# A change to a kernel

A Trainium2 kernel in raw Bass. Each change is traced through the code before it is run; then its result is given, and at the end why.

## The inputs

From the reference program:

~~~python
D_MODEL = 1024
BATCH = 1
SEQ = 2048
DEPTH = 1
MEM_LEN = 256
SB_HEADS = 4
SB_HEAD_DIM = 128
SB_WIDTH = SB_HEADS * SB_HEAD_DIM
Q_BLOCK = 128
POOL_WINDOWS = (2, 4, 8, 16)
POOL_GROUPS = 4
POOL_GROUP_DIM = 128
POOL_WIDTH = POOL_GROUPS * POOL_GROUP_DIM
LRU_BLOCKS = 8
LRU_BLOCK_DIM = 64
LRU_WIDTH = LRU_BLOCKS * LRU_BLOCK_DIM
CONV_WIDTH = 4
LRU_C = 8.0
XA_HEADS = 4
XA_HEAD_DIM = 128
XA_WIDTH = XA_HEADS * XA_HEAD_DIM
N_BRANCH = 4
BRANCH_WIDTH = 512
DN_ALPHA = (2 * DEPTH) ** 0.25
DN_BETA = (8 * DEPTH) ** -0.25
LN_EPS = 1e-5
SPLIT_SIZES = (SB_WIDTH, SB_WIDTH, SB_WIDTH, SB_WIDTH, POOL_WIDTH, POOL_WIDTH, LRU_WIDTH, LRU_WIDTH, XA_WIDTH, XA_WIDTH, N_BRANCH * D_MODEL)
IN_WIDTH = 10 * 512 + N_BRANCH * D_MODEL
kernel_name = 'hybrid_stickbreak_pool_rglru_memxattn'
_drawn_inputs = setup_inputs
def setup_inputs(seed: int = 0) -> dict:
    key = jax.random.key(seed)
    ks = jax.random.split(key, 20)
    f32 = jnp.float32
    nrm = lambda k, shape, fan_in, mult=1.0: jax.random.normal(k, shape, f32) * (fan_in ** -0.5) * mult
    x = jax.random.normal(ks[0], (BATCH, SEQ, D_MODEL), f32)
    mem = jax.random.normal(ks[1], (BATCH, MEM_LEN, D_MODEL), f32)
    w_in = nrm(ks[2], (DEPTH, D_MODEL, IN_WIDTH), D_MODEL)
    w_pool = nrm(ks[3], (DEPTH, POOL_GROUPS, POOL_GROUP_DIM, POOL_GROUP_DIM), POOL_GROUP_DIM)
    pool_scale = 1.0 + 0.02 * jax.random.normal(ks[4], (DEPTH, POOL_WIDTH), f32)
    conv_w = nrm(ks[5], (DEPTH, CONV_WIDTH, LRU_WIDTH), CONV_WIDTH)
    conv_b = 0.01 * jax.random.normal(ks[6], (DEPTH, LRU_WIDTH), f32)
    w_rg = nrm(ks[7], (DEPTH, LRU_BLOCKS, LRU_BLOCK_DIM, LRU_BLOCK_DIM), LRU_BLOCK_DIM)
    b_rg = 0.01 * jax.random.normal(ks[8], (DEPTH, LRU_WIDTH), f32)
    w_ig = nrm(ks[9], (DEPTH, LRU_BLOCKS, LRU_BLOCK_DIM, LRU_BLOCK_DIM), LRU_BLOCK_DIM)
    b_ig = 0.01 * jax.random.normal(ks[10], (DEPTH, LRU_WIDTH), f32)
    a_c = jax.random.uniform(ks[11], (DEPTH, LRU_WIDTH), f32, minval=0.9, maxval=0.999)
    sig = a_c ** (1.0 / LRU_C)
    lru_L = jnp.log(sig) - jnp.log1p(-sig)
    w_mem_kv = nrm(ks[12], (DEPTH, D_MODEL, 2 * XA_WIDTH), D_MODEL)
    w_branch = nrm(ks[13], (DEPTH, N_BRANCH, BRANCH_WIDTH, D_MODEL), BRANCH_WIDTH, DN_BETA)
    w_out = nrm(ks[14], (DEPTH, D_MODEL, D_MODEL), D_MODEL, DN_BETA)
    ln_g = 1.0 + 0.02 * jax.random.normal(ks[15], (DEPTH, D_MODEL), f32)
    ln_b = 0.02 * jax.random.normal(ks[16], (DEPTH, D_MODEL), f32)
    return {'x': x, 'mem': mem, 'w_in': w_in, 'w_pool': w_pool, 'pool_scale': pool_scale,
            'conv_w': conv_w, 'conv_b': conv_b, 'w_rg': w_rg, 'b_rg': b_rg, 'w_ig': w_ig, 'b_ig': b_ig,
            'lru_L': lru_L, 'w_mem_kv': w_mem_kv, 'w_branch': w_branch, 'w_out': w_out,
            'ln_g': ln_g, 'ln_b': ln_b}
def setup_inputs(seed=0):
    import zlib
    import numpy as np
    out = dict(_drawn_inputs(seed))
    spreads = {}
    factors = {'mem': 6.048,
     'pool_scale': 200.0,
     'conv_b': 200.0,
     'b_rg': 200.0,
     'b_ig': 200.0,
     'w_mem_kv': 5.701,
     'ln_g': 23.431,
     'ln_b': 23.421,
     'conv_w': 25.984,
     'w_rg': 64.0,
     'w_ig': 37.592,
     'lru_L': 44.536}
    for name, (base, spread) in spreads.items():
        noise = np.random.default_rng([zlib.crc32(name.encode()), seed]).standard_normal(out[name].shape)
        drawn = base * np.exp(spread * noise) if base else spread * noise
        out[name] = __import__('jax').numpy.asarray(drawn.astype(out[name].dtype))
    for name, factor in factors.items():
        out[name] = (out[name] * factor).astype(out[name].dtype)
    return out
~~~

## The kernel

This version passes the check below. Parts that the changes do not touch are left out, as marked.

~~~python
from contextlib import ExitStack
import concourse.bass as bass
from concourse import mybir
F32 = mybir.dt.float32
F32R = mybir.dt.float32r
ALU = mybir.AluOpType
ACT = mybir.ActivationFunctionType
AX_X = mybir.AxisListType.X
P = 128
SEQ = 2048
D = 1024
MEM = 256
HALVES = 2
T = SEQ // HALVES
C = 512
NC = T // C
KD = D // P
HEADS = 4
KB = HEADS
NB = 4
FT = D // P
TB = T // P
SCALE = float(P) ** -0.5
LN_EPS = 1e-5
LRU_C = 8.0
ALPHA = 2.0 ** 0.25
TAPS = 4
XP = 4
# ... lines 29 to 40 left out
def wait_if(engine, semaphore, count):
    if not (isinstance(count, int) and count <= 0):
        engine.wait_ge(semaphore, count)
# ... lines 44 to 57 left out
def build(nc, xt, xrow, memt, w8, w4, wgate, wpool, prm, cst, ln_g, ln_b, out):
    with ExitStack() as ctx:
        base = (nc.sbuf_base + 31) // 32 * 32
        def at(name, offset, shape, dt=F32):
            return nc.alloc_sbuf_tensor_at(name, [P] + shape, dt, offset=base + offset)
        def sem(name):
            return ctx.enter_context(nc.semaphore(name))
        KIB = 1024
        XH = at("XH", 0, [KD, T], F32R)
        XL = at("XL", 32 * KIB, [KD, T], F32R)
        YH = at("YH", 64 * KIB, [KB, T], F32R)
        YL = at("YL", 80 * KIB, [KB, T], F32R)
        RAW = [at(f"RAW{i}", (96 + 4 * i) * KIB, [KD, P]) for i in range(2)]
        WH = [at(f"WH{i}", (104 + 4 * i) * KIB, [KD, P], F32R) for i in range(2)]
# ... lines 72 to 75 left out
        R1, R2, RC = 132 * KIB, 164 * KIB, 204 * KIB
# ... lines 77 to 81 left out
        PRM = at("PRM", RC + 2304, [KB, P_ALL])
        GP = at("GP", RC + 2464, [P_ALL])
        HSTATE = at("HSTATE", RC + 2528, [KB])
        LHALO = at("LHALO", RC + 2560, [KB, 4])
# ... lines 86 to 92 stand in the diff
        PHI = [at(f"PHI{i}", R1 + (8 + 2 * i) * KIB if i < 3 else R2 + 36 * KIB, [C], F32R) for i in range(4)]
        PLO = [at(f"PLO{i}", R1 + (14 + 2 * i) * KIB if i < 3 else R2 + 38 * KIB, [C], F32R) for i in range(4)]
        ARG = [at(f"ARG{i}", R1 + (20 + 2 * i) * KIB, [C]) for i in range(4)]
# ... lines 96 to 102 stand in the diff
        KL = at("KL", R2 + 16 * KIB, [SEQ], F32R)
# ... lines 104 to 111 stand in the diff
        PLH = at("PLH", p0, [T], F32R)
        PLL = at("PLL", p0 + 4 * KIB, [T], F32R)
        PG = at("PG", p0 + 8 * KIB, [T])
# ... lines 115 to 125 left out
        LA = at("LA", l0 + 20 * KIB, [T])
        LG = at("LG", R2 + (T + 8) * 4 + 8 * KIB, [T])
# ... lines 128 to 146 stand in the diff
        vm_keep = nc.dram_tensor("vm_keep", (HEADS, P, MEM // P * P), F32).ap()
        def bank(name):
            return ctx.enter_context(nc.psum_tensor(name, [P, C], F32))
        PJ = [[bank(f"PJ{p}{c}") for c in range(NC)] for p in range(2)]
        Z = [bank(f"Z{i}") for i in range(2)]
        ACC = bank("ACC")
# ... lines 153 to 158 stand in the diff
        pj_free = sem("pj_free")
        b_raw = [sem(f"b_raw{i}") for i in range(2)]
        b_hi, b_lo, branch_done = sem("b_hi"), sem("b_lo"), sem("branch_done")
        c_in, c_made = sem("c_in"), sem("c_made")
        m_in, m_hi, m_lo = sem("m_in"), sem("m_hi"), sem("m_lo")
        mk_hi, mk_kept = sem("mk_hi"), sem("mk_kept")
        x_in, x_hi, x_lo = [sem(f"x_in{i}") for i in range(XP)], sem("x_hi"), sem("x_lo")
        q_hi, k_hi, v_t, v_tr, v_blk = sem("q_hi"), sem("k_hi"), sem("v_t"), sem("v_tr"), sem("v_blk")
        sb_sig = sem("sb_sig")
        kv_back, kv_kept = sem("kv_back"), sem("kv_kept")
        z_done, e_step, p_done, p_masked = sem("z_done"), sem("e_step"), sem("p_done"), sem("p_masked")
        m_done, p_hi, p_lo = sem("m_done"), sem("p_hi"), sem("p_lo")
        acc_done, arg_done, w_done, w_masked = sem("acc_done"), sem("arg_done"), sem("w_done"), sem("w_masked")
        pv_done = sem("pv_done")
        y_f, y_hi, y_lo = sem("y_f"), sem("y_hi"), sem("y_lo")
        gate_sig, gated, merged = sem("gate_sig"), sem("gated"), sem("merged")
        pw_in, pw_hi, pw_lo = sem("pw_in"), sem("pw_hi"), sem("pw_lo")
        pu_step, pl_f, pl_hi, pl_lo = sem("pu_step"), sem("pl_f"), sem("pl_hi"), sem("pl_lo")
        p_sig, p_silu, mix_done = sem("p_sig"), sem("p_silu"), sem("mix_done")
        gw_in, gw_hi, gw_lo = sem("gw_in"), sem("gw_hi"), sem("gw_lo")
        lu_step, xc_hi, xc_lo, gates_done, l_act, l_dve = (sem("lu_step"), sem("xc_hi"), sem("xc_lo"),
                                                           sem("gates_done"), sem("l_act"), sem("l_dve"))
# ... lines 181 to 199 stand in the diff
        def _(sp):
            def w8_index(half, k):
                return MEM_TILES + k
            def load_w8(half, k, p):
                tile = first_tile(half, 0) + k
                sp.wait_ge(w_lo, tile - 1)
                sp.dma_start(RAW[p][:], w8[bass.ds(w8_index(half, k), 1)].rearrange("o p n -> (o p) n")
                             ).then_inc(w_raw[p], 16)
# ... lines 208 to 227 stand in the diff
                    at0 = (M0, M1, M2, M3)[n]
                    def pair_of_tiles(i, half=half):
                        for p in range(2):
                            load_w8(half, at0 + 2 * i + p, p)
                            f = 2 * i + p
                            wait_if(sp, b_lo, (half * NB + n) * FT + f - 1)
                            sp.dma_start(BRAW[p][:], w4[bass.ds(n * FT + f, 1)].rearrange("o p n -> (o p) n")
                                         ).then_inc(b_raw[p], 16)
                    each(sp, half == 0 and n == 0, FT // 2, pair_of_tiles)
                    if n < 3:
# ... lines 238 to 272 stand in the diff
                                                  start=(k == 0 and n == 0), stop=(k == KD - 1 and n == 2))
                mm.then_inc(tile_done, 1)
            pe.wait_ge(c_made, 5)
            pe.wait_ge(m_lo, 1)
            for h in range(HEADS):
                p = h % 2
                pe.wait_ge(w_lo, h + 1)
                if h >= 2:
                    pe.wait_ge(pj_free, h - 1)
# ... lines 282 to 297 left out
            def scores(half, h, s):
                s0 = half * HEADS * NS[0] + h * NS[half]
                c, b, a, first, end, diag = STEPS[half][s]
# ... lines 301 to 315 left out
            def attention(half, h):
# ... lines 317 to 327 left out
                for s in range(EARLY, ns + USE):
# ... lines 329 to 331 left out
                    if 0 <= r < ns:
                        c, b, a, first, end, diag = steps[r]
# ... lines 334 to 343 left out
                    if r >= 0:
                        c, b, a, first, end, diag = steps[r]
# ... lines 346 to 354 left out
                    if 0 <= r < ns:
                        c, b, a, first, end, diag = steps[r]
# ... lines 357 to 362 left out
            def merge_pair(half, n, i, behind=None):
                pair = (first_tile(half, (M0, M1, M2, M3)[n])) // 2 + i
                b0 = (half * NB + n) * FT
                for p in range(2):
# ... lines 367 to 377 left out
                    mm.then_inc(branch_done, 1)
            def merge(half, n, behind=None):
                if behind:
                    merge_pair(half, n, 0, behind)
# ... lines 382 to 391 stand in the diff
                        scores(half, h, s)
                    product(1, pair + 1)
# ... lines 394 to 457 left out
                            mm.then_inc(tr_done, 1)
                head(0)
# ... lines 460 to 477 stand in the diff
                act.add_instruction(mybir.InstLoadActFuncSet(
                    name=nc.get_next_instruction_name(), engine=mybir.EngineType.Activation,
                    act_func_set_id=number))
            def split_w(pair, p):
                act.wait_ge(w_raw[p], 16 * pair + 16)
# ... lines 483 to 488 stand in the diff
                    act.wait_ge(branch_done, 2 * pair + p - 1)
                nc.scalar.copy(BH[p][:], BRAW[p][:]).then_inc(b_hi, 1)
            act.wait_ge(c_in, 32)
            for dst, col, n in ((IDENT, C_ID, P), (SUFFIX, C_SUF, P), (CARRY, C_CAR, P), (DIAG, C_DIAG, P)):
                nc.scalar.copy(dst[:], CRAW[:, col:col + n]).then_inc(c_made, 1)
            nc.scalar.copy(COUNT[:].rearrange("p a b -> p (a b)"), CRAW[:, C_CNT:C_ALL]).then_inc(c_made, 1)
            act.wait_ge(small, 2)
            table(SET_EXP_TANH)
# ... lines 497 to 502 stand in the diff
                act.wait_ge(tile_done, h + 1)
                nc.scalar.copy(KMA[0][:, h, :], PJ[h % 2][0][:, 0:MEM]).then_inc(mk_hi, 1)
# ... lines 505 to 522 stand in the diff
                            nc.scalar.activation(GT[p][:, c * C:(c + 1) * C], PJ[p][c][:],
                                                 ACT.Sigmoid).then_inc(gate_sig, 1)
                        if not (last and n == NB - 1):
# ... lines 526 to 548 left out
            def attention(half, h):
# ... lines 550 to 552 left out
                for s in range(EARLY, ns + SUMS):
# ... lines 554 to 565 left out
                    if s == 5 and half == 0:
                        act.wait_ge(v_blk, 2 * (hh + 1))
                        for i, kk in enumerate((KH, KL)):
                            act.dma_start(k_keep[bass.ds(h, 1), i].rearrange("o p n -> (o p) n"),
                                          kk[:, 0:T].bitcast(F32)).then_inc(kv_kept, 16)
                        act.dma_start(v_keep[bass.ds(h, 1)].rearrange("o p n -> (o p) n"),
# ... lines 572 to 584 stand in the diff
                    pair = first_tile(half) // 2 + 2 * h
                    wait_if(act, pv_done, s0)
# ... lines 587 to 592 stand in the diff
                        act.dma_start(V[:, 0:TB, :].rearrange("p b d -> p (b d)"),
                                      v_keep[bass.ds(h, 1)].rearrange("o p n -> (o p) n")).then_inc(kv_back, 16)
                    act.wait_ge(tile_done, 2 * pair + 1)
                    for c in range(NC):
                        nc.scalar.mul(QH[:, c * C:(c + 1) * C], PJ[0][c][:], SCALE).then_inc(q_hi, 1)
                    split_w(pair + 1, 0)
                    act.wait_ge(tile_done, 2 * pair + 2)
                    for c in range(NC):
                        nc.scalar.copy(KH[:, half * T + c * C:half * T + (c + 1) * C], PJ[1][c][:]).then_inc(k_hi, 1)
                    split_w(pair + 1, 1)
                    table(SET_SIGMOID)
                    act.wait_ge(tile_done, 2 * pair + 3)
                    wait_if(act, y_lo, half * Y_HALF + NC * h)
                    for c in range(NC):
                        nc.scalar.activation(SG[:, c * C:(c + 1) * C], PJ[0][c][:], ACT.Sigmoid).then_inc(sb_sig, 1)
                    table(SET_EXP_LN)
                    for s in range(EARLY):
                        softplus(half, h, s)
                    split_w(pair + 2, 0)
# ... lines 612 to 617 stand in the diff
                nc.scalar.copy(WPH[:], WPR[:]).then_inc(pw_hi, 1)
                for g in range(HEADS):
# ... lines 620 to 624 left out
                    nc.scalar.copy(PLH[:], PS[POOL_OUT[g]][:, HALO:]).then_inc(pl_hi, 1)
                    act.wait_ge(tile_done, 2 * pair + 2)
# ... lines 627 to 661 left out
                def head(h, half=half):
# ... lines 663 to 686 left out
                    act.wait_ge(tile_done, 2 * pair + 2)
                    act.wait_ge(y_lo, half * Y_HALF + (3 * KB + h) * NC)
                    for c in range(NC):
                        nc.scalar.activation(AG[:, c * C:(c + 1) * C], PJ[1][c][:], ACT.Sigmoid).then_inc(x_sig, 1)
                    split_w(pair + 1, 1)
# ... lines 692 to 713 stand in the diff
            def link(ins):
                chain[0] += 1
                ins.then_inc(small, 1)
                dve.wait_ge(small, chain[0])
            V_ = nc.vector
            def copy(dst, src):
                return V_.tensor_scalar(dst, src, 1.0, None, ALU.mult)
# ... lines 721 to 736 left out
            link(V_.tensor_scalar(acc, acc, -2.0 * LRU_C, None, ALU.mult))
            link(V_.tensor_scalar(e, L, 0.0, LRU_C, ALU.min, ALU.mult))
            link(V_.tensor_tensor(PRM[:, :, P_NSP], acc, e, ALU.add))
# ... lines 740 to 745 stand in the diff
                dve.wait_ge(mk_hi, h + 1)
                V_.tensor_tensor(KMA[1][:, h, :], PJ[h % 2][0][:, 0:MEM], KMA[0][:, h, :].bitcast(F32),
                                 ALU.subtract).then_inc(pj_free, 1)
# ... lines 749 to 766 stand in the diff
                dst = YH[:, h, s] if isinstance(h, int) else YH[:, bass.ds(h, 1), s].rearrange("p o n -> p (o n)")
                copy(dst, src).then_inc(y_hi, 1)
            def softplus(half, h, s):
                s0 = half * HEADS * NS[0] + h * NS[half]
                masked = (half * HEADS + h) * ND + sum(step[5] for step in STEPS[half][:s + 1])
                c, b, a, first, end, diag = STEPS[half][s]
# ... lines 773 to 785 left out
            def attention(half, h):
# ... lines 787 to 793 left out
                for s in range(EARLY, ns + USE):
                    r = s - SUMS
                    if 0 <= r < ns:
# ... lines 797 to 800 left out
                        V_.scalar_tensor_tensor(g, ACC[:, a:C], -1.0, g, ALU.mult, ALU.add).then_inc(arg_done, 1)
# ... lines 802 to 804 left out
                    if r >= 0 and steps[r][4]:
                        c = steps[r][0]
                        dve.wait_ge(pv_done, s0 + r + 1)
                        g = SG[:, c * C:(c + 1) * C]
# ... lines 809 to 823 stand in the diff
                        mm = V_.scalar_tensor_tensor(QL[:, s], PJ[0][c][:], SCALE, QH[:, s].bitcast(F32),
                                                     ALU.mult, ALU.subtract)
                    mm.then_inc(pj_free, 1)
# ... lines 827 to 830 left out
                    mm.then_inc(pj_free, 1)
# ... lines 832 to 846 left out
                for g in range(HEADS):
# ... lines 848 to 861 left out
                    cur, lo = PU, 0
# ... lines 863 to 950 left out
                def head(h, half=half):
# ... lines 952 to 982 left out
                    mm.then_inc(pj_free, 1)
                    for c in range(NC):
                        for m in range(MEM // P):
                            dve.wait_ge(tr_done, 2 * (NC * hh + c) + m + 1)
                            V_.tensor_copy(PT[c][:, m, :], BR[c][m][:]).then_inc(pt_done, 1)
                head(0)
                with dve.Fori(1, HEADS) as h:
                    head(h)
# ... lines 991 to 1025 stand in the diff
            def rest_w(pair, p):
                pool.wait_ge(w_hi, 2 * pair + p + 1)
                G_.tensor_tensor(WL[p][:], RAW[p][:], WH[p][:].bitcast(F32), ALU.subtract).then_inc(w_lo, 1)
            def rest_b(pair, p):
                pool.wait_ge(b_hi, 2 * pair + p + 1)
                G_.tensor_tensor(BL[p][:], BRAW[p][:], BH[p][:].bitcast(F32), ALU.subtract).then_inc(b_lo, 1)
            def rest_y(half, n, h, c, src):
                pool.wait_ge(y_hi, half * Y_HALF + (n * KB + h) * NC + c + 1)
                s = slice(c * C, (c + 1) * C)
                if isinstance(h, int):
                    hi, lo = YH[:, h, s], YL[:, h, s]
# ... lines 1037 to 1042 stand in the diff
                tile0 = first_tile(half, (M0, M1, M2, M3)[n])
                g0 = (half * NB + n) * FT
                def pair(i, last):
                    for p in range(2):
                        f = 2 * i + p
                        if not (last and n == NB - 1):
# ... lines 1049 to 1054 stand in the diff
                            MERGED[:, bass.ds(f, 1), :].rearrange("p o n -> p (o n)")
                        G_.tensor_tensor(d, d, GT[p][:], ALU.add).then_inc(merged, 1)
                rest_b(g0 // 2, 0)
                rest_b(g0 // 2, 1)
                if n == 0:
                    pool.wait_ge(pv_done, HEADS * (NS[0] + half * NS[1]))
                    G_.memset(MERGED[:], 0.0).then_inc(zeroed, 1)
                    pool.wait_ge(zeroed, half + 1)
# ... lines 1063 to 1072 left out
            def attention(half, h):
                steps, ns = STEPS[half], NS[half]
                s0 = half * HEADS * NS[0] + h * ns
                for s in range(EARLY, ns + USE):
                    r = s - SUMS
                    if 0 <= r < ns and steps[r][5]:
# ... lines 1079 to 1081 left out
                        G_.tensor_tensor(m, m, DIAG[:], ALU.mult).then_inc(w_masked, 1)
# ... lines 1083 to 1085 left out
                    if r >= 0 and steps[r][4]:
                        c = steps[r][0]
                        rest_y(half, 0, h, c, SG[:, c * C:(c + 1) * C])
# ... lines 1089 to 1097 stand in the diff
                    rest_w(pair + 1, 1)
                    for s in range(EARLY):
                        rest_p(half, h, s)
# ... lines 1101 to 1105 left out
                G_.tensor_tensor(WPL[:], WPR[:], WPH[:].bitcast(F32), ALU.subtract).then_inc(pw_lo, 1)
# ... lines 1107 to 1131 left out
                def head(h, half=half):
# ... lines 1133 to 1136 left out
                    rest_w(pair + 1, 1)
                head(0)
                with pool.Fori(1, HEADS) as h:
# ... lines 1140 to 1149 stand in the diff
    import numpy as np
    import concourse.bacc as bacc
    from concourse.bass_utils import run_bass_kernel_spmd
# ... lines 1153 to 1164 left out
    xt = x.reshape(HALVES, T, KD, P).transpose(0, 3, 2, 1)
# ... lines 1166 to 1192 left out
~~~

## The check

Each version is built for the chip and then run in the instruction-level simulator with its race detector on. The run must end, and the outputs must be finite and agree with the reference within bounds. A version can fail by a data race, a semaphore race, a deadlock, NaN or inf, wrong values, a read of memory that it has not written, or a refusal by the build. The simulator fills memory that was never written with NaN and refuses most reads of bytes that still belong to an earlier tile.

## Change 1, to the kernel above

~~~diff
--- before.py
+++ after.py
@@ -86,7 +86,7 @@
         PHALO = at("PHALO", RC + 2624, [KB, HALO])
         SM = at("SM", RC + 2880, [32])
         SM2 = at("SM2", RC + 3008, [64])
-        XRAW = at("XRAW", R1, [KD, T])
+        STATS = at("STATS", RC + 3264, [TB, 12])
         MERGED = at("MERGED", R1, [FT, T])
         E = [at(f"E{i}", R1 + 2 * i * KIB, [C]) for i in range(2)]
         PF = [at(f"PF{i}", R1 + (4 + 2 * i) * KIB, [C]) for i in range(2)]
@@ -96,7 +96,10 @@
         W = [at(f"W{i}", R1 + (28 + 2 * i) * KIB, [C]) for i in range(2)]
         VT = at("VT", R1 + 28 * KIB, [T])
         CRAW = at("CRAW", R1, [C_ALL])
-        MRAW = at("MRAW", R1 + 8 * KIB, [KD, MEM])
+        MRAW = at("MRAW", R1 + 4 * KIB, [KD, MEM])
+        MTH = at("MTH", R1 + 12 * KIB, [KD, MEM], F32R)
+        MTL = at("MTL", R1 + 20 * KIB, [KD, MEM], F32R)
+        XRAW = at("XRAW", R2, [KD, T])
         QH = at("QH", R2, [T], F32R)
         QL = at("QL", R2 + 4 * KIB, [T], F32R)
         KH = at("KH", R2 + 8 * KIB, [SEQ], F32R)
@@ -104,8 +107,6 @@
         V = at("V", R2 + 24 * KIB, [SEQ // P, P])
         SG = at("SG", R2 + 32 * KIB, [T])
         GT = [at(f"GT{i}", R2 + (32 + 4 * i) * KIB, [T]) for i in range(2)]
-        MTH = at("MTH", R2, [KD, MEM], F32R)
-        MTL = at("MTL", R2 + 8 * KIB, [KD, MEM], F32R)
         PU = at("PU", R2, [HALO + T])
         PS = [at(f"PS{i}", R2 + (i + 1) * (HALO + T) * 4, [HALO + T]) for i in range(2)]
         p0 = R2 + 3 * (HALO + T) * 4
@@ -128,19 +129,20 @@
         WGR = at("WGR", l0 + 24 * KIB, [2, P])
         WGH = at("WGH", l0 + 25 * KIB, [2, P], F32R)
         WGL = at("WGL", l0 + 26 * KIB, [2, P], F32R)
-        KMA = [at(f"KMA{i}", R2 + (16 + 4 * i) * KIB, [HEADS, MEM], F32R) for i in range(2)]
-        VMA = at("VMA", R2 + 24 * KIB, [HEADS, MEM // P, P])
+        KMA = [at(f"KMA{i}", (64 + 4 * i) * KIB, [HEADS, MEM], F32R) for i in range(2)]
+        VMA = at("VMA", 72 * KIB, [HEADS, MEM // P, P])
         KM = [at(f"KM{i}", R2 + (12 + i) * KIB, [MEM], F32R) for i in range(2)]
         VM = at("VM", R2 + 14 * KIB, [MEM // P, P])
         AG = at("AG", R2 + 8 * KIB, [T])
         PR = [at(f"PR{c}", R2 + (16 + 4 * c) * KIB, [C // P, MEM]) for c in range(NC)]
         PT = [at(f"PT{c}", R2 + (24 + 4 * c) * KIB, [MEM // P, C]) for c in range(NC)]
-        MH = [at(f"MH{i}", (64 + 4 * i) * KIB, [KD, P], F32R) for i in range(2)]
-        ML = [at(f"ML{i}", (80 + 4 * i) * KIB, [KD, P], F32R) for i in range(2)]
-        XIN = [at(f"XIN{i}", R2 + 4 * i * KIB, [D]) for i in range(2)]
-        RES = [at(f"RES{i}", R2 + (8 + 4 * i) * KIB, [D]) for i in range(2)]
-        LNG = at("LNG", R2 + 16 * KIB, [D])
-        LNB = at("LNB", R2 + 20 * KIB, [D])
+        MH = [at(f"MH{i}", (16 + 4 * i) * KIB, [KD, P], F32R) for i in range(2)]
+        ML = [at(f"ML{i}", (24 + 4 * i) * KIB, [KD, P], F32R) for i in range(2)]
+        LNG = at("LNG", 48 * KIB, [D])
+        LNB = at("LNB", 52 * KIB, [D])
+        WO = [[at("WO0H", R2, [KD, C], F32R), at("WO0L", R2 + 16 * KIB, [KD, C], F32R)],
+              [at("WO1H", 0, [KD, C], F32R), at("WO1L", 32 * KIB, [KD, C], F32R)]]
+        RES = [at(f"RES{t}", (64 + 4 * t) * KIB, [D]) for t in range(TB)]
         k_keep = nc.dram_tensor("k_keep", (HEADS, 2, P, T), F32).ap()
         v_keep = nc.dram_tensor("v_keep", (HEADS, P, TB * P), F32).ap()
         km_keep = nc.dram_tensor("km_keep", (HEADS, 2, P, MEM), F32).ap()
@@ -153,6 +155,7 @@
         OB = bank("OB")
         BR = [[Z[0], Z[1]], [ACC, OB]]
         ZB = [Z[0], Z[1], PJ[1][0], PJ[1][1]]
+        ROWS = PJ[0] + Z + PJ[1] + [ACC, OB]
         w_raw = [sem(f"w_raw{i}") for i in range(2)]
         w_hi, w_lo = sem("w_hi"), sem("w_lo")
         tile_done = sem("tile_done")
@@ -181,19 +184,21 @@
         km_back, vm_back, xq_hi, x_sig, x_silu = sem("km_back"), sem("vm_back"), sem("xq_hi"), sem("x_sig"), sem("x_silu")
         sc_done, mx_done, ex_done, nm_done = sem("sc_done"), sem("mx_done"), sem("ex_done"), sem("nm_done")
         tr_done, pt_done, xo_done = sem("tr_done"), sem("pt_done"), sem("xo_done")
-        wo_hi, wo_lo = sem("wo_hi"), sem("wo_lo")
+        part_done, part_free = sem("part_done"), sem("part_free")
         mt_hi, mt_lo = sem("mt_hi"), sem("mt_lo")
-        xr_in = [sem(f"xr_in{i}") for i in range(2)]
-        ln_in, res_step, std_done = sem("ln_in"), sem("res_step"), sem("std_done")
-        o_ready, o_out = sem("o_ready"), [sem(f"o_out{i}") for i in range(2)]
-        small, xc_f, l_var, xm_step, var_done, zeroed = (sem("small"), sem("xc_f"), sem("l_var"), sem("xm_step"),
-                                                         sem("var_done"), sem("zeroed"))
+        xr_in = [sem(f"xr_in{i}") for i in range(TB)]
+        ln_in, std_done = sem("ln_in"), sem("std_done")
+        o_ready, o_out = sem("o_ready"), sem("o_out")
+        small, xc_f, l_var, xm_step, var_done, zeroed, stat_done = (sem("small"), sem("xc_f"), sem("l_var"), sem("xm_step"),
+                                                         sem("var_done"), sem("zeroed"), sem("stat_done"))
         STEPS = [steps_of(h) for h in range(HALVES)]
         NS = [len(s) for s in STEPS]
         ND = NC * (C // P)
         def first_tile(half, phase=0):
             return MEM_TILES + half * PER_HALF + phase
         M0, POOL0, M1, LRU0, M2, XA0, M3, WO0 = 16, 24, 32, 40, 48, 56, 64, 72
+        PIECES = [(0, 6), (6, KD)]
+        SPLITS = 2 * TB + 1
         Y_HALF = NB * KB * NC
         block = ctx.enter_context(nc.Block())
         @block.sync
@@ -208,20 +213,20 @@
             sp.dma_start(CRAW[:], cst).then_inc(c_in, 16)
             sp.dma_start(PRM[:], prm).then_inc(c_in, 16)
             sp.dma_start(MRAW[:], memt).then_inc(m_in, 16)
+            def load_x(half, j):
+                k = slice(j * KD // XP, (j + 1) * KD // XP)
+                sp.dma_start(XRAW[:, k, :], xt[half, :, k, :]).then_inc(x_in[j], 16)
             for k in range(MEM_TILES):
                 if k >= 2:
                     sp.wait_ge(w_lo, k - 1)
                 sp.dma_start(RAW[k % 2][:], w8[k]).then_inc(w_raw[k % 2], 16)
+                if 1 <= k <= XP:
+                    load_x(0, k - 1)
             for half in range(HALVES):
-                if half == 0:
-                    sp.wait_ge(c_made, 5)
-                    sp.wait_ge(m_lo, 1)
-                else:
-                    sp.wait_ge(mt_lo, TB * half)
-                for j in range(XP):
-                    k = slice(j * KD // XP, (j + 1) * KD // XP)
-                    sp.dma_start(XRAW[:, k, :], xt[half, :, k, :]).then_inc(x_in[j], 16)
-                with sp.Fori(0, 2 * HEADS) as i:
+                first = 0
+                if half:
+                    first = 1
+                with sp.Fori(first, 2 * HEADS) as i:
                     for p in range(2):
                         load_w8(half, 2 * i + p, p)
                 for n in range(NB):
@@ -238,35 +243,39 @@
                         with sp.Fori(0, HEADS) as i:
                             for p in range(2):
                                 load_w8(half, at0 + FT + 2 * i + p, p)
-                with sp.Fori(0, FT // 2) as i:
-                    for p in range(2):
-                        load_w8(half, WO0 + 2 * i + p, p)
+                for k in range(6):
+                    load_w8(half, WO0 + k, k % 2)
                 sp.wait_ge(y_lo, (half + 1) * Y_HALF)
-                sp.wait_ge(xo_done, (half + 1) * HEADS * NC)
-                sp.wait_ge(y_hi, (half + 1) * Y_HALF)
+                sp.wait_ge(branch_done, (half + 1) * NB * FT)
+                for t in range(TB):
+                    g = half * TB + t
+                    sp.dma_start(RES[t][:], xrow[g * P:(g + 1) * P, :]).then_inc(xr_in[t], 16)
+                sp.wait_ge(tile_done, first_tile(half, WO0))
                 sp.dma_start(LNG[:], ln_g.rearrange("(o d) -> o d", o=1).partition_broadcast(P)).then_inc(ln_in, 16)
                 sp.dma_start(LNB[:], ln_b.rearrange("(o d) -> o d", o=1).partition_broadcast(P)).then_inc(ln_in, 16)
+                for k in range(6, FT):
+                    load_w8(half, WO0 + k, k % 2)
+                if half + 1 < HALVES:
+                    for k in range(2):
+                        load_w8(half + 1, k, k)
+                    sp.wait_ge(part_done, TB * (half + 1))
+                    for j in range(XP):
+                        load_x(half + 1, j)
                 for t in range(TB):
                     g = half * TB + t
-                    if t >= 2:
-                        sp.wait_ge(pj_free, first_tile(half, WO0) + t - 1)
-                    sp.dma_start(XIN[t % 2][:], xrow[g * P:(g + 1) * P, :]).then_inc(xr_in[t % 2], 16)
-                    if t >= 1:
-                        sp.wait_ge(o_ready, g)
-                        sp.dma_start(out[(g - 1) * P:g * P, :], RES[(t - 1) % 2][:]).then_inc(o_out[(t - 1) % 2], 16)
-                g = (half + 1) * TB
-                sp.wait_ge(o_ready, g)
-                sp.dma_start(out[(g - 1) * P:g * P, :], RES[(TB - 1) % 2][:]).then_inc(o_out[(TB - 1) % 2], 16)
-            for p in range(2):
-                sp.wait_ge(o_out[p], 16 * HALVES * TB // 2)
+                    sp.wait_ge(o_ready, g + 1)
+                    sp.dma_start(out[g * P:(g + 1) * P, :], RES[t][:]).then_inc(o_out, 16)
+            sp.wait_ge(o_out, 16 * HALVES * TB)
         @block.tensor
         def _(pe):
-            def product(p, pair, last=True):
+            def product(p, pair, x_parts=None):
                 tile = 2 * pair + p
                 pe.wait_ge(w_lo, tile + 1)
                 if not (isinstance(pair, int) and pair == 0):
                     pe.wait_ge(pj_free, tile - 1)
                 for k in range(KD):
+                    if x_parts is not None and k % (KD // XP) == 0:
+                        pe.wait_ge(x_lo, x_parts + k // (KD // XP) + 1)
                     for n, (w, x) in enumerate(((WH, XH), (WH, XL), (WL, XH))):
                         for c in range(NC):
                             mm = nc.tensor.matmul(PJ[p][c][:], w[p][:, k, :], x[:, k, c * C:(c + 1) * C],
@@ -382,10 +391,9 @@
                 with pe.Fori(1 if behind else 0, FT // 2) as i:
                     merge_pair(half, n, i)
             for half in range(HALVES):
-                pe.wait_ge(x_lo, XP * (half + 1))
                 def head(h, half=half):
                     pair = first_tile(half) // 2 + 2 * h
-                    product(0, pair)
+                    product(0, pair, x_parts=XP * half)
                     product(1, pair)
                     product(0, pair + 1)
                     for s in range(EARLY):
@@ -460,18 +468,25 @@
                 with pe.Fori(1, HEADS) as h:
                     head(h)
                 merge(half, 3, lambda: turned_use((half + 1) * HEADS))
-                pe.wait_ge(w_lo, first_tile(half, WO0) + FT)
-                for t in range(TB):
-                    g = half * TB + t
-                    tile = first_tile(half, WO0) + t
-                    pe.wait_ge(mt_lo, g + 1)
-                    pe.wait_ge(pj_free, tile - 1)
-                    for k in range(KD):
-                        for n, (m, w) in enumerate(((MH, XH), (MH, XL), (ML, XH))):
-                            for c in range(NC):
-                                mm = nc.tensor.matmul(PJ[t % 2][c][:], m[t % 2][:, k, :], w[:, k, c * C:(c + 1) * C],
+                tile0 = first_tile(half, WO0)
+                for part in range(2):
+                    pe.wait_ge(w_lo, tile0 + 4 * (part + 1))
+                    wo_h, wo_l = WO[part]
+                    for t in range(TB):
+                        split = half * SPLITS + part * TB + t + 2
+                        if part:
+                            pe.wait_ge(part_free, half * TB + t + 1)
+                        else:
+                            pe.wait_ge(pj_free, tile0 if t >= 4 else tile0 - 1)
+                        for k in range(KD):
+                            if k == 0 and part == 0 and t == 0:
+                                pe.wait_ge(mt_lo, split - 1)
+                            if k == (PIECES[1][0] if part == 0 and t == 0 else 0):
+                                pe.wait_ge(mt_lo, split)
+                            for n, (m, w) in enumerate(((MH, wo_h), (MH, wo_l), (ML, wo_h))):
+                                mm = nc.tensor.matmul(ROWS[t][:], m[t % 2][:, k, :], w[:, k, :],
                                                       start=(k == 0 and n == 0), stop=(k == KD - 1 and n == 2))
-                    mm.then_inc(tile_done, 1)
+                        mm.then_inc(tile_done if part else part_done, 1)
         @block.scalar
         def _(act):
             def table(number):
@@ -483,6 +498,10 @@
                 if not (isinstance(pair, int) and pair == 0):
                     act.wait_ge(tile_done, 2 * pair + p - 1)
                 nc.scalar.copy(WH[p][:], RAW[p][:]).then_inc(w_hi, 1)
+            def split_out(half, k):
+                tile0 = first_tile(half, WO0)
+                act.wait_ge(w_raw[k % 2], 8 * (tile0 + k - k % 2) + 16)
+                nc.scalar.copy(WO[k // 4][0][:, :, (k % 4) * P:(k % 4 + 1) * P], RAW[k % 2][:]).then_inc(w_hi, 1)
             def split_b(pair, p):
                 act.wait_ge(b_raw[p], 16 * pair + 16)
                 if not (isinstance(pair, int) and pair == 0):
@@ -497,6 +516,12 @@
             nc.scalar.activation(SM[:, KB:2 * KB], SM[:, 0:KB], ACT.Exp, scale=-1.0).then_inc(m_hi, 1)
             act.wait_ge(m_in, 16)
             nc.scalar.copy(MTH[:], MRAW[:]).then_inc(m_hi, 1)
+            def split_x(half, j):
+                k = slice(j * KD // XP, (j + 1) * KD // XP)
+                act.wait_ge(x_in[j], 16 * (half + 1))
+                if half:
+                    act.wait_ge(tile_done, first_tile(half))
+                nc.scalar.copy(XH[:, k, :], XRAW[:, k, :]).then_inc(x_hi, 1)
             split_w(0, 0)
             split_w(0, 1)
             for h in range(HEADS):
@@ -505,18 +530,23 @@
                 split_w(h // 2 + 1, h % 2)
             for h in range(HEADS):
                 split_w((HEADS + h) // 2 + 1, h % 2)
+                split_x(0, h)
             act.wait_ge(pj_free, MEM_TILES)
             for h in range(HEADS):
                 for i in range(2):
                     act.dma_start(km_keep[h, i], KMA[i][:, h, :].bitcast(F32)).then_inc(mk_kept, 16)
                 act.dma_start(vm_keep[h], VMA[:, h].rearrange("p m d -> p (m d)")).then_inc(mk_kept, 16)
-            act.wait_ge(mk_kept, 48 * HEADS)
             def merge(half, n):
                 tile0 = first_tile(half, (M0, M1, M2, M3)[n])
                 g0 = (half * NB + n) * FT
                 def pair(i, last):
                     for p in range(2):
                         f = 2 * i + p
+                        if last and n == NB - 1 and p:
+                            act.wait_ge(xo_done, (half + 1) * HEADS * NC)
+                            act.wait_ge(y_lo, (half + 1) * Y_HALF)
+                            for j in range(4):
+                                split_out(half, j)
                         act.wait_ge(tile_done, tile0 + f + 1)
                         wait_if(act, merged, g0 + f - 1)
                         for c in range(NC):
@@ -572,13 +602,8 @@
                                       V[:, 0:TB, :].rearrange("p b d -> p (b d)")).then_inc(kv_kept, 16)
             for half in range(HALVES):
                 if half:
-                    split_w(first_tile(half) // 2, 0)
-                    split_w(first_tile(half) // 2, 1)
-                for j in range(XP):
-                    k = slice(j * KD // XP, (j + 1) * KD // XP)
-                    act.wait_ge(x_in[j], 16 * (half + 1))
-                    act.wait_ge(tile_done, first_tile(half))
-                    nc.scalar.copy(XH[:, k, :], XRAW[:, k, :]).then_inc(x_hi, 1)
+                    for j in range(XP):
+                        split_x(half, j)
                 def head(h, half=half):
                     hh = half * HEADS + h
                     s0 = half * HEADS * NS[0] + h * NS[half]
@@ -587,6 +612,7 @@
                     wait_if(act, v_blk, 2 * hh)
                     wait_if(act, kv_kept, 48 * h if half == 0 else 48 * HEADS)
                     if half:
+                        act.wait_ge(x_lo, XP * (half + 1))
                         for i, kk in enumerate((KH, KL)):
                             act.dma_start(kk[:, 0:T].bitcast(F32), k_keep[bass.ds(h, 1), i].rearrange("o p n -> (o p) n")
                                           ).then_inc(kv_back, 16)
@@ -612,6 +638,7 @@
                     attention(half, h)
                 each(act, half == 0, HEADS, head)
                 act.wait_ge(kv_kept, 48 * HEADS)
+                act.wait_ge(mk_kept, 48 * HEADS)
                 merge(half, 0)
                 act.dma_start(WPR[:].rearrange("p g n -> p (g n)"), wpool).then_inc(pw_in, 16)
                 act.wait_ge(pw_in, 16 * (half + 1))
@@ -692,22 +719,30 @@
                 each(act, half == 0, HEADS, head)
                 merge(half, 3)
                 tile0 = first_tile(half, WO0)
-                with act.Fori(0, FT // 2) as i:
-                    for p in range(2):
-                        act.wait_ge(w_raw[p], 8 * tile0 + 16 * i + 16)
-                        act.wait_ge(tile_done, tile0)
-                        nc.scalar.copy(XH[:, :, bass.ds((2 * i + p) * P, P)], RAW[p][:]).then_inc(w_hi, 1)
+                act.wait_ge(tile_done, tile0)
                 table(SET_SQRT)
-                for t in range(TB + 1):
-                    if t < TB:
-                        act.wait_ge(merged, (half + 1) * NB * FT)
-                        act.wait_ge(tile_done, tile0 + max(t - 1, 0))
-                        act.wait_ge(branch_done, (half + 1) * NB * FT)
+                for s in range(2 * TB):
+                    part, t = s // TB, s % TB
+                    if s == 0:
+                        for k, end in PIECES:
+                            act.wait_ge(merged, (half * NB + NB - 1) * FT + end)
+                            nc.scalar.copy(MH[0][:, k:end, :], MERGED[:, k:end, 0:P]).then_inc(mt_hi, 1)
+                    else:
+                        act.wait_ge(part_done, half * TB + min(max(s - 1, 0), TB))
+                        act.wait_ge(tile_done, tile0 + max(s - 1 - TB, 0))
                         nc.scalar.copy(MH[t % 2][:], MERGED[:, :, t * P:(t + 1) * P]).then_inc(mt_hi, 1)
-                    if t:
+                    if 1 <= s <= 4:
+                        split_out(half, 3 + s)
+                    if half + 1 < HALVES and s == TB + 3:
+                        for p in range(2):
+                            act.wait_ge(w_raw[p], 8 * first_tile(half + 1) + 16)
+                            nc.scalar.copy(WH[p][:], RAW[p][:]).then_inc(w_hi, 1)
+                    if s > TB:
                         g = half * TB + t - 1
                         act.wait_ge(var_done, g + 1)
                         nc.scalar.activation(SM2[:, 16:17], SM2[:, 13:14], ACT.Sqrt).then_inc(std_done, 1)
+                act.wait_ge(var_done, (half + 1) * TB)
+                nc.scalar.activation(SM2[:, 16:17], SM2[:, 13:14], ACT.Sqrt).then_inc(std_done, 1)
         @block.vector
         def _(dve):
             chain = [0]
@@ -740,6 +775,10 @@
             link(V_.memset(HSTATE[:], 0.0))
             link(V_.memset(LHALO[:], 0.0))
             link(V_.memset(PHALO[:], 0.0))
+            def rest_x(half, j):
+                k = slice(j * KD // XP, (j + 1) * KD // XP)
+                dve.wait_ge(x_hi, XP * half + j + 1)
+                V_.tensor_tensor(XL[:, k, :], XRAW[:, k, :], XH[:, k, :].bitcast(F32), ALU.subtract).then_inc(x_lo, 1)
             dve.wait_ge(m_hi, 2)
             V_.tensor_tensor(MTL[:], MRAW[:], MTH[:].bitcast(F32), ALU.subtract).then_inc(m_lo, 1)
             for h in range(HEADS):
@@ -749,18 +788,31 @@
             for h in range(HEADS):
                 dve.wait_ge(tile_done, HEADS + h + 1)
                 V_.tensor_copy(VMA[:, h].rearrange("p m d -> p (m d)"), PJ[h % 2][0][:, 0:MEM]).then_inc(pj_free, 1)
+                rest_x(0, h)
             def merge(half, n):
                 tile0 = first_tile(half, (M0, M1, M2, M3)[n])
                 g0 = (half * NB + n) * FT
-                with dve.Fori(0, FT // 2) as i:
+                def product(f, p):
+                    dve.wait_ge(branch_done, g0 + f + 1)
+                    dve.wait_ge(gate_sig, 2 * (g0 + f + 1))
+                    for c in range(NC):
+                        s = slice(c * C, (c + 1) * C)
+                        mm = V_.tensor_tensor(GT[p][:, s], BR[p][c][:], GT[p][:, s], ALU.mult)
+                    mm.then_inc(pj_free, 1)
+                last = n == NB - 1
+                with dve.Fori(0, FT // 2 - last) as i:
                     for p in range(2):
-                        f = 2 * i + p
-                        dve.wait_ge(branch_done, g0 + f + 1)
-                        dve.wait_ge(gate_sig, 2 * (g0 + f + 1))
-                        for c in range(NC):
-                            s = slice(c * C, (c + 1) * C)
-                            mm = V_.tensor_tensor(GT[p][:, s], BR[p][c][:], GT[p][:, s], ALU.mult)
-                        mm.then_inc(pj_free, 1)
+                        product(2 * i + p, p)
+                if last:
+                    product(FT - 2, 0)
+                    for k in range(4):
+                        rest_out(half, k)
+                    product(FT - 1, 1)
+            def rest_out(half, k):
+                s = slice((k % 4) * P, (k % 4 + 1) * P)
+                hi, lo = (w[:, :, s] for w in WO[k // 4])
+                dve.wait_ge(w_hi, first_tile(half, WO0) + k + 1)
+                V_.tensor_tensor(lo, RAW[k % 2][:], hi.bitcast(F32), ALU.subtract).then_inc(w_lo, 1)
             def keep_y(half, n, h, c, src):
                 dve.wait_ge(y_f, half * Y_HALF + (n * KB + h) * NC + c + 1)
                 s = slice(c * C, (c + 1) * C)
@@ -809,15 +861,16 @@
                         V_.tensor_tensor(g, OB[:], g, ALU.mult).then_inc(y_f, 1)
                         keep_y(half, 0, h, c, g)
             for half in range(HALVES):
-                for j in range(XP):
-                    k = slice(j * KD // XP, (j + 1) * KD // XP)
-                    dve.wait_ge(x_hi, XP * half + j + 1)
-                    V_.tensor_tensor(XL[:, k, :], XRAW[:, k, :], XH[:, k, :].bitcast(F32), ALU.subtract
-                                     ).then_inc(x_lo, 1)
+                if half:
+                    dve.wait_ge(o_ready, TB * half)
+                    for j in range(XP):
+                        rest_x(half, j)
+                    dve.wait_ge(o_out, 16 * TB * half)
                 def head(h, half=half):
                     hh = half * HEADS + h
                     s0 = half * HEADS * NS[0] + h * NS[half]
                     pair = first_tile(half) // 2 + 2 * h
+                    dve.wait_ge(mk_kept, 48 * HEADS)
                     for c in range(NC):
                         s = slice(c * C, (c + 1) * C)
                         dve.wait_ge(q_hi, NC * hh + c + 1)
@@ -991,35 +1044,36 @@
                 x_output(HEADS - 1)
                 merge(half, 3)
                 tile0 = first_tile(half, WO0)
-                with dve.Fori(0, FT // 2) as i:
-                    for p in range(2):
-                        s = bass.ds((2 * i + p) * P, P)
-                        dve.wait_ge(w_hi, tile0 + 2 * i + p + 1)
-                        V_.tensor_tensor(XL[:, :, s], RAW[p][:], XH[:, :, s].bitcast(F32), ALU.subtract
-                                         ).then_inc(w_lo, 1)
-                dve.wait_ge(ln_in, 32 * (half + 1))
-                for t in range(TB):
-                    g = half * TB + t
-                    p = t % 2
-                    dve.wait_ge(tile_done, tile0 + t + 1)
-                    dve.wait_ge(xr_in[p], 16 * (half * TB // 2 + t // 2 + 1))
-                    if g >= 2:
-                        dve.wait_ge(o_out[p], 16 * (half * TB // 2 + t // 2))
-                    for c in range(NC):
-                        s = slice(c * C, (c + 1) * C)
-                        mm = V_.scalar_tensor_tensor(RES[p][:, s], XIN[p][:, s], ALPHA, PJ[p][c][:], ALU.mult, ALU.add)
-                    mm.then_inc(pj_free, 1)
-                    dve.wait_ge(pj_free, tile0 + t + 1)
-                    for c in range(NC):
-                        link(V_.bn_stats(SM2[:, 6 * c:6 * c + 6], RES[p][:, c * C:(c + 1) * C]))
-                    link(V_.bn_aggr(SM2[:, 12:14], SM2[:, 0:12].rearrange("p (c k) -> p c k", c=2)))
-                    wait_if(dve, std_done, g)
-                    V_.tensor_scalar(SM2[:, 13:14], SM2[:, 13:14], LN_EPS, None, ALU.add).then_inc(var_done, 1)
-                    dve.wait_ge(std_done, g + 1)
-                    link(V_.reciprocal(SM2[:, 17:18], SM2[:, 16:17]))
-                    link(V_.tensor_scalar(RES[p][:], RES[p][:], SM2[:, 12:13], SM2[:, 17:18], ALU.subtract, ALU.mult))
-                    link(V_.tensor_tensor(RES[p][:], RES[p][:], LNG[:], ALU.mult))
-                    V_.tensor_tensor(RES[p][:], RES[p][:], LNB[:], ALU.add).then_inc(o_ready, 1)
+                for part in range(2):
+                    s = slice(part * C, (part + 1) * C)
+                    for t in range(TB):
+                        g = half * TB + t
+                        if part:
+                            dve.wait_ge(tile_done, tile0 + t + 1)
+                        else:
+                            dve.wait_ge(part_done, g + 1)
+                            dve.wait_ge(xr_in[t], 16 * (half + 1))
+                        V_.scalar_tensor_tensor(RES[t][:, s], RES[t][:, s], ALPHA, ROWS[t][:], ALU.mult, ALU.add
+                                                ).then_inc(pj_free if part else part_free, 1)
+                        if part == 0:
+                            dve.wait_ge(part_free, g + 1)
+                            V_.bn_stats(STATS[:, t, 0:6], RES[t][:, s]).then_inc(stat_done, 1)
+                            if t < 4:
+                                rest_out(half, 4 + t)
+                            continue
+                        dve.wait_ge(pj_free, tile0 + t + 1)
+                        link(V_.bn_stats(STATS[:, t, 6:12], RES[t][:, s]))
+                        dve.wait_ge(stat_done, g + 1)
+                        link(V_.bn_aggr(SM2[:, 12:14], STATS[:, t, :].rearrange("p (c k) -> p c k", c=2)))
+                        wait_if(dve, std_done, g)
+                        V_.tensor_scalar(SM2[:, 13:14], SM2[:, 13:14], LN_EPS, None, ALU.add).then_inc(var_done, 1)
+                        dve.wait_ge(std_done, g + 1)
+                        link(V_.reciprocal(SM2[:, 17:18], SM2[:, 16:17]))
+                        link(V_.tensor_scalar(RES[t][:], RES[t][:], SM2[:, 12:13], SM2[:, 17:18], ALU.subtract,
+                                              ALU.mult))
+                        dve.wait_ge(ln_in, 32 * (half + 1))
+                        link(V_.tensor_tensor(RES[t][:], RES[t][:], LNG[:], ALU.mult))
+                        V_.tensor_tensor(RES[t][:], RES[t][:], LNB[:], ALU.add).then_inc(o_ready, 1)
         @block.gpsimd
         def _(pool):
             G_ = nc.gpsimd
@@ -1037,6 +1091,12 @@
                 else:
                     hi, lo = (y[:, bass.ds(h, 1), s].rearrange("p o n -> p (o n)") for y in (YH, YL))
                 G_.tensor_tensor(lo, src, hi.bitcast(F32), ALU.subtract).then_inc(y_lo, 1)
+            def rest_merged(half, s, piece):
+                t = s % TB
+                k, end = PIECES[piece] if s == 0 else (0, KD)
+                pool.wait_ge(mt_hi, half * SPLITS + s + 1 + (piece if s == 0 else 1))
+                G_.tensor_tensor(ML[t % 2][:, k:end, :], MERGED[:, k:end, t * P:(t + 1) * P],
+                                 MH[t % 2][:, k:end, :].bitcast(F32), ALU.subtract).then_inc(mt_lo, 1)
             for k in range(MEM_TILES + 2):
                 rest_w(k // 2, k % 2)
             def merge(half, n):
@@ -1049,6 +1109,8 @@
                             rest_w(tile0 // 2 + i + 1, p)
                         if not last:
                             rest_b(g0 // 2 + i + 1, p)
+                        if last and n == NB - 1 and p:
+                            rest_merged(half, 0, 0)
                         pool.wait_ge(pj_free, tile0 + f + 1)
                         wait_if(pool, merged, g0 + f)
                         d = MERGED[:, f, :] if isinstance(f, int) else \
@@ -1089,9 +1151,6 @@
                     if s == 4:
                         rest_w(first_tile(half) // 2 + 2 * h + 2, 1)
             for half in range(HALVES):
-                if half:
-                    rest_w(first_tile(half) // 2, 0)
-                    rest_w(first_tile(half) // 2, 1)
                 def head(h, half=half):
                     pair = first_tile(half) // 2 + 2 * h
                     rest_w(pair + 1, 0)
@@ -1140,10 +1199,12 @@
                     head(h)
                 x_output(HEADS - 1)
                 merge(half, 3)
-                for t in range(TB):
-                    pool.wait_ge(mt_hi, half * TB + t + 1)
-                    G_.tensor_tensor(ML[t % 2][:], MERGED[:, :, t * P:(t + 1) * P], MH[t % 2][:].bitcast(F32),
-                                     ALU.subtract).then_inc(mt_lo, 1)
+                rest_merged(half, 0, 1)
+                for s in range(1, 2 * TB):
+                    rest_merged(half, s, 0)
+                    if half + 1 < HALVES and s == TB + 3:
+                        rest_w(first_tile(half + 1) // 2, 0)
+                        rest_w(first_tile(half + 1) // 2, 1)
 def _tiles(np, w, rows, cols):
     return w.reshape(rows // P, P, cols // P, P).transpose(2, 1, 0, 3).reshape(cols // P, P, rows // P * P)
 def kernel(**inputs):
~~~

### Trace

1. Hunks in order.
   - XRAW moves from R1 to R2. STATS is new at RC+3264. MRAW goes to R1+4K, MTH to R1+12K, MTL to R1+20K.
   - KMA/VMA go to 64K..76K (under YH). MH/ML go to 16K..32K (in XH). LNG/LNB go to 48K..56K (in XL).
   - WO[0] is at R2..R2+32K, WO[1] at 0 and 32K. RES becomes eight tiles at 64K..96K.
   - ROWS names the eight banks. New semaphores are part_done, part_free, stat_done, xr_in[8] and a single o_out.
   - sp: x loads move into the memory loop, the first two weight tiles of half 1 are prefetched, output loads are reordered.
   - pe: x is waited for in parts, and the output product runs in two column parts.
   - act: split_out, split_x, and the mk_kept wait moved.
   - dve: rest_x, rest_out and the two-part layer norm.
   - pool: rest_merged and the prefetch rests.

2. Space. Does CRAW, now with 4 KiB before MRAW, still fit? Four 128-column matrices give 2048 bytes, and PRM begins at RC+2304, which suggests a 256-byte COUNT and about 2304 bytes in all. STATS is 8*12*4 = 384 bytes, from RC+3264 (the end of SM2, 3008+256) to RC+3648. WO0L ends at R2+32K, exactly where GT begins. MTL ends at R1+28K.

3. XRAW in R2, half 0. Nothing printed uses R2 before these loads. QH is written after `tile_done`, and the product waits for `x_lo` 1 to 4, so dve has finished reading XRAW. In half 1 the k_keep loads into KH follow `act.wait_ge(x_lo, XP * (half + 1))`. sp reloads XRAW after `part_done` 8, by which time PE has finished with WO[0]. Both reuses are ordered.

4. KMA/VMA under YH. act issues 3 DMAs per head, 48 a head and 192 in all. dve's `wait_ge(mk_kept, 48 * HEADS)` precedes its first keep_y, and pool's YL write waits for y_hi. KMA[0], written by act, is ordered before its DMA through mk_hi, dve and pj_free 8.

5. Does the startup hang? With h=0, act splits tile 6 (`tile_done` 5), then x part 0. dve needs `tile_done` 5, then x_hi 1. The last trip splits tile 9 on `tile_done` 8, which needs dve's earlier trips only. No cycle appears.

6. Output-phase counts, half 0: first_tile = 8 and WO0 gives tile0 = 80.
   - mt_lo: s=0 gives two increments, later s one each. PE waits `split` = part*8+t+2, so t=0 waits for 1 then 2, t=1 for 3, and the last for 17 = SPLITS.
   - pool's mt_hi waits are 1, 2, 3 and so on to 17.
   - MH[t%2] at s waits for s-1 finished rows, so the user at s-2 is done.
   - Banks: t<4 uses PJ[0] and Z, last used by f=6, covered by pj_free 79. t>=4 uses PJ[1], ACC and OB, covered by 80. Part 1 waits for part_free t+1.

7. Can pool block in `rest_merged(half, 0, 0)` before its add of f=7? It needs mt_hi 1, so act needs tile_done 80 and merged 24+6 = 30. Pool has already added f=6, so 31 is reached. Tile 79 needs pj_free 78, which does not depend on f=7. Act's second piece waits for 32 and comes after the first increment. This is live.

8. RES is loaded after all branch_done, so YH/YL readers have ended. LNG/LNB and WO[1] follow tile_done 80. STATS is written under stat_done and link before bn_aggr. o_out 128 covers all eight stores before dve writes YH again, and half 1's stores come later.

9. w_lo now. Its increments come from two engines: pool's `rest_w` and dve's `rest_out`. The removed act code held each output tile on `act.wait_ge(tile_done, tile0)`, so pool's last rest (tile 79) came first. split_out for k=0..3 has no such wait. What orders tile 79's increment before tile 80's?
   - pool does rest_w(79) in merge 3 at i=2, p=1, after its add of f=4 and before its add of f=5.
   - act calls split_out(0) at i=3, p=1, before `act.wait_ge(tile_done, tile0 + f + 1)` and before the f=7 `merged` wait. For f=6 it had waited for merged g0+5, which covers f=0..4 only. That stops just short of rest_w(79).
   - sp loads tile 80 at w_lo 79, meaning tiles 0..78. Its f=7 BRAW wait is b_lo g0+6, reached by f=5's rest, before rest_w(79).
   - dve reaches `rest_out(half, 0)` after `product(FT - 2, 0)`, which needs branch_done and gate_sig for f=6, and then w_hi 81. Tile 78's product needs w_lo 79 only. The w_hi 80 before it is act's, not pool's.
   - xo_done and act's y_lo wait were met before merge 3's tail and say nothing of tile 79.
   The printed lines show no edge from pool's increment for 79 to dve's increment for 80.

10. Consequence. PE's product of tile 79 waits w_lo >= 80, and sp's load of tile 81 into RAW[1] also waits 80. Pool's 79 increments plus dve's for tile 80 reach 80 while pool may still be reading RAW[1] and writing WL[1]. So either increment can meet the wait. In likely time, pool is well ahead, because tile 78's 48 matmuls of 512 columns outlast one pool subtraction. Values would then be right, and only a check of order would object. PE's merge_pair body is partly left out, so an unseen wait there could add the edge.

11. The other hand-over of w_lo, dve's tile 87 to pool's tile 88: act splits tile 88 at s=11 after tile_done 82. That needs part 1, which waited w_lo tile0+8 = 88. This one is ordered, unlike step 9.

12. w_raw counts: k=0 waits 8*80+16 = 656 = 41 even loads; k=1 the same for odd ones. In half 1, sp begins at i=1 after prefetching tiles 88 and 89, and act's counter for 88 is 720 = 45 loads. These agree.

13. Weighing. Layout, counts and liveness hold. The one open place is w_lo: two engines increment it with no printed order around the value 80, and two waits stand on that value. No wrong data is expected on the usual schedule, so the first objection would be a semaphore race, with RAW[1] the memory at stake. The forecast is a failure by semaphore race, with some chance that a left-out wait lets it pass.

Verdict before the run: it fails with a semaphore race (chance of passing: 42 in 100).

### Result

The version failed with a semaphore race.

~~~text
SemaphoreRace: DVE (I-10732) increments semaphore 103:w_lo from 80 to 81 and is not ordered after SP (I-480)'s wait for it >= 80, which can be met by Pool (I-12906) (incremented it to 80) and also by this update: on hardware the wait may pass after either.
~~~

## Trying a fix

Step 9 of the trace found it: Pool's tile 79 brings `w_lo` to 80, DVE's `rest_out(half, 0)` brings it to 81, and SP's wait for 80 guards tile 81's load into RAW[1]. Making DVE wait for `w_lo` 80 first orders both waits' hand-over, in each half.

~~~diff
--- before.py
+++ after.py
@@ -813,4 +813,5 @@
                 hi, lo = (w[:, :, s] for w in WO[k // 4])
                 dve.wait_ge(w_hi, first_tile(half, WO0) + k + 1)
+                dve.wait_ge(w_lo, first_tile(half, WO0) + k)
                 V_.tensor_tensor(lo, RAW[k % 2][:], hi.bitcast(F32), ALU.subtract).then_inc(w_lo, 1)
             def keep_y(half, n, h, c, src):
~~~

DVE's step to 81 now follows Pool's step to 80, so the waits of SP and PE for 80 need Pool's increment. Later calls wait on DVE's own count. No cycle is seen: Pool's rest of tile 79 follows its add of f=4, whose product DVE finished earlier. The same line covers tile 159 in half 1. The remaining risk is a fault in the output phase or half 1 that the first one hid. Chance of passing: 83 in 100.

The patched version passed the check.

The run confirms that the added wait gives the order that was missing; the patched version was not run on a chip. It cures the fault: in half 0 DVE's first output rest now waits for Pool's rest of tile 79. The text before the patch with "`w_lo` 80" with "in each half" is wrong for half 1, where the wait is for 160. It gives up the chance of that rest running before Pool's. One wait ahead of `for k in range(4):` would also do, since later calls wait on DVE's own count.

## Why change 1 failed

An increment that a wait does not count is safe when ordered after the wait, or after the increments that the wait counted; DVE's was ordered after neither. In the passing kernel `act.wait_ge(tile_done, tile0)` stood before each output copy, and the last product before it needed Pool's last rest, so Pool came first.

A chip could be harmed: the Trainium skill's page "Trainium Architecture — The Big Picture" says engines synchronize only through semaphores, so tile 81 could land in `RAW[1]` while Pool reads it, or PE could read `WL[1]` early. That late-Pool schedule was not run.

The trace in hindsight. Steps 9 and 10 decided it and hold: step 9 found the missing edge, and step 10 named both waits that stand on the value. Steps 2 and 5 lean on left-out lines (the width of COUNT, the memory products), and step 10 left open an unseen wait in `merge_pair`; the message settles that no such wait orders the pair. Step 11's clearing of the tile 87 to 88 hand-over agrees with the patched version passing without a change there. The 42 percent chance of passing was generous, since step 9 had already ruled out each printed edge.

To carry over. When a change lets a second engine raise a shared counting semaphore earlier, list every wait that the two engines' increments can now meet in another order, and check that each increment the wait does not count is ordered after that wait or after the increments that it counted. Ordering the new engine's first increment after the old engine's last is one way; a removed wait on another engine may have been that order.
